# A change to a kernel

A Trainium2 kernel in raw Bass. Each change is traced through the code before it is run; then its result is given, and at the end why.

## The inputs

From the reference program:

~~~python
D_MODEL = 1024
BATCH = 1
SEQ = 256
DEPTH = 2
BLOCK = 128
MLA_HEADS = 8
MLA_NOPE = 64
MLA_ROPE = 32
MLA_V = 64
MLA_Q_RANK = 256
MLA_KV_RANK = 128
ROPE_BASE = 10000.0
CONV_CH = 256
CONV_GROUPS = 4
CONV_WIDTH = 31
SWA_HEADS = 4
SWA_KV_HEADS = 2
SWA_HEAD_DIM = 64
WINDOW = 128
MLA_OUT = MLA_HEADS * MLA_V
SWA_OUT = SWA_HEADS * SWA_HEAD_DIM
D_MIX = MLA_OUT + CONV_CH + SWA_OUT
IN_SPLITS = (MLA_Q_RANK, MLA_KV_RANK, MLA_ROPE, 2 * CONV_CH,
             SWA_HEADS * SWA_HEAD_DIM, SWA_KV_HEADS * SWA_HEAD_DIM, SWA_KV_HEADS * SWA_HEAD_DIM)
D_IN = 256 + 128 + 32 + 512 + 256 + 128 + 128
N_SUBKEYS = 128
N_EXPERTS = N_SUBKEYS * N_SUBKEYS
PEER_HEADS = 8
PEER_QDIM = 256
PEER_TOPK = 16
DN_ALPHA = (2 * DEPTH) ** 0.25
DN_BETA = (8 * DEPTH) ** -0.25
EPS = 1e-6
ADA_SCALE = 0.1
kernel_name = "hybrid_mla_conformer_swa_peer_deepnorm"
_drawn_inputs = setup_inputs
def setup_inputs(seed: int = 0) -> dict:
    key = jax.random.key(seed)
    ks = jax.random.split(key, 32)
    f32 = jnp.float32
    L, D = DEPTH, D_MODEL
    def nrm(k, shape, scale):
        return jax.random.normal(k, shape, f32) * scale
    def gain(k, shape):
        return 1.0 + 0.02 * jax.random.normal(k, shape, f32)
    return {
        "x": nrm(ks[0], (BATCH, SEQ, D), 1.0),
        "c": nrm(ks[1], (BATCH, D), 1.0),
        "w_ada": nrm(ks[2], (L, D, 6 * D), ADA_SCALE * D ** -0.5),
        "b_ada": nrm(ks[3], (L, 6 * D), 0.02),
        "w_in": nrm(ks[4], (L, D, D_IN), D ** -0.5),
        "g_q": gain(ks[5], (L, MLA_Q_RANK)),
        "w_uq": nrm(ks[6], (L, MLA_Q_RANK, MLA_HEADS * (MLA_NOPE + MLA_ROPE)), MLA_Q_RANK ** -0.5),
        "g_kv": gain(ks[7], (L, MLA_KV_RANK)),
        "w_ukv": nrm(ks[8], (L, MLA_KV_RANK, MLA_HEADS * (MLA_NOPE + MLA_V)), MLA_KV_RANK ** -0.5),
        "w_dw": nrm(ks[9], (L, CONV_WIDTH, CONV_CH), CONV_WIDTH ** -0.5),
        "b_dw": nrm(ks[10], (L, CONV_CH), 0.02),
        "g_conv": gain(ks[11], (L, CONV_CH)),
        "b_conv": nrm(ks[12], (L, CONV_CH), 0.02),
        "w_pw": nrm(ks[13], (L, CONV_CH, CONV_CH), CONV_CH ** -0.5),
        "b_pw": nrm(ks[14], (L, CONV_CH), 0.02),
        "sinks": nrm(ks[15], (L, SWA_HEADS), 1.0),
        "w_o": nrm(ks[16], (L, D_MIX, D), DN_BETA * D_MIX ** -0.5),
        "g_ln1": gain(ks[17], (L, D)),
        "b_ln1": nrm(ks[18], (L, D), 0.02),
        "w_pq": nrm(ks[19], (L, D, PEER_HEADS * PEER_QDIM), D ** -0.5),
        "sub_keys": nrm(ks[20], (L, PEER_HEADS, 2, N_SUBKEYS, PEER_QDIM // 2), (PEER_QDIM // 2) ** -0.5),
        "u_tab": nrm(ks[21], (L, N_EXPERTS, D), D ** -0.5),
        "v_tab": nrm(ks[22], (L, N_EXPERTS, D), DN_BETA),
        "g_ln2": gain(ks[23], (L, D)),
        "b_ln2": nrm(ks[24], (L, D), 0.02),
    }
def setup_inputs(seed=0):
    import zlib
    import numpy as np
    out = dict(_drawn_inputs(seed))
    spreads = {}
    factors = {'g_q': 4.278, 'g_kv': 3.329, 'g_conv': 2.699, 'b_conv': 3.123, 'sinks': 5.752}
    for name, (base, spread) in spreads.items():
        noise = np.random.default_rng([zlib.crc32(name.encode()), seed]).standard_normal(out[name].shape)
        drawn = base * np.exp(spread * noise) if base else spread * noise
        out[name] = __import__('jax').numpy.asarray(drawn.astype(out[name].dtype))
    for name, factor in factors.items():
        out[name] = (out[name] * factor).astype(out[name].dtype)
    return out
~~~

## The kernel

This version passes the check below. Parts that the changes do not touch are left out, as marked.

~~~python
import concourse.bass as bass
from concourse import mybir
from concourse.alu_op_type import AluOpType as ALU
from contextlib import ExitStack
F32 = mybir.dt.float32
U32 = mybir.dt.uint32
ACT = mybir.ActivationFunctionType
AX = mybir.AxisListType
P = 128
LAYERS = 2
D = 1024
SEQ = 256
TB = SEQ // P
KC = D // P
Q_RANK, KV_RANK, ROPE, CONV, TAPS = 256, 128, 32, 256, 31
MH, NOPE, MV = 8, 64, 64
QK = NOPE + ROPE
SH, SKV, SD = 4, 2, 64
AH = MH + SH
O_CQ, O_CKV, O_KR, O_CONV = 0, 256, 384, 416
O_QS, O_KS, O_VS = 928, 1184, 1312
D_IN = 1440
PROJ_N = D_IN // 3
CC = CONV // P
PAD = TAPS - 1
PH, PK, TOPK, NSUB = 8, 128, 16, 128
NEXP = NSUB * NSUB
GROUPS = PH * TB
ADA_N = 6 * D // GROUPS
# ... lines 30 to 44 left out
C_ONES = C_IOTA + NCAND
# ... lines 46 to 49 left out
SPAN = 4
# ... lines 51 to 56 left out
ADA_C = ADA_N // P
ADA_FIRST = 6
COLS_B = 6 * KC
GT1_ROW, SC2_ROW, SH2_ROW, GT2_ROW = range(4)
TICK = [None]
def hold(eng, sem, value):
    eng.wait_ge(sem, value)
    if not isinstance(value, int):
        eng.sem_inc(TICK[0], 1)
class Chain:
# ... lines 67 to 71 left out
    def sync(self):
        hold(self.eng, self.sem, self.base + self.n)
# ... lines 74 to 87 left out
def build(nc, x, c, w_ada, b_ada, w_in, g_q, w_uq, g_kv, w_ukv, w_dw, b_dw, g_conv, b_conv, w_pw,
          b_pw, sinks, w_o, g_ln1, b_ln1, w_pq, sub_keys, u_tab, v_tab, g_ln2, b_ln2, consts, out):
    ctx = ExitStack()
    with ctx:
        def sb(name, shape, dt=F32):
            return ctx.enter_context(nc.sbuf_tensor(name, shape, dt))
        cst = sb("cst", [P, C_END])
        win = sb("win", [P, KC * D_IN])
        ring = sb("ring", [P, UR + VR, D])
        wo = sb("wo", [P, KC * D])
        wpq = sb("wpq", [P, 2, KC * 2 * PK])
        mods = sb("mods", [P, 4, D])
# ... lines 100 to 106 stand in the diff
        skT = sb("skT", [P, 2 * PH, NSUB])
        ccol = sb("ccol", [P, KC])
# ... lines 109 to 111 left out
        wdT = sb("wdT", [P, CC, TAPS])
# ... lines 113 to 147 left out
        ones_col = cst[:, C_ONES:C_ONES + 1]
# ... lines 149 to 151 left out
        def view(t, lo, *shape):
            n = 1
            for d in shape:
                n *= d
            ap = t[:, lo:lo + n]
            if len(shape) == 2:
                return ap.rearrange("p (a b) -> p a b", a=shape[0])
            if len(shape) == 3:
                return ap.rearrange("p (a b c) -> p a b c", a=shape[0], b=shape[1])
            return ap
        def rows(ap, parts, shape):
            return ap[0:parts].rearrange("p (a b) -> p a b", a=shape)
        def over(ap, n):
            return ap.unsqueeze(1).to_broadcast([P, n, ap.shape[1]])
        def each(ap, n):
# ... lines 167 to 172 stand in the diff
        wuq = view(small, 0, 2, MH * QK)
        wukv = view(small, 1536, MH * (NOPE + MV))
        wpw = view(small, 2560, CC, CONV)
        rr = ring[:, :, :].rearrange("p s n -> p (s n)")
        proj = view(rr, 0, TB, D_IN)
        qrows = [view(rr, 2880 + t * MH * QK, MH, QK) for t in range(TB)]
        krows = [view(rr, 4416 + t * MH * QK, MH, QK) for t in range(TB)]
        vrows = [view(rr, 5952 + t * MH * MV, MH, MV) for t in range(TB)]
        pT = view(rr, 2880, AH, 2, P)
# ... lines 182 to 186 left out
        S = view(win, 5632, AH, 2 * P)
# ... lines 188 to 190 left out
        cqT = view(win, 10300, 2, SEQ)
        ckvT = view(win, 10812, SEQ)
        wdraw = view(win, 11068, CONV)
        orow, oT = h, hT
        hnT = cacc
        sk_raw = view(win, 0, 2 * PH, PK)
        eq = view(junk, 0, TOPK // 2, NCAND)
        pb = [ctx.enter_context(nc.psum_tensor(f"pb{i}", [P, 512], F32)) for i in range(8)]
        Y = [(pb[0], pb[1]), (pb[2], pb[3])]
# ... lines 200 to 217 stand in the diff
        conv_col_made conv_act conv_pw_made conv_pw_out sc_made mask_out max_ready exp_out pT_made
        pT_out o_made o_out oT_made oT_out mix_made ln1_done h2_ready h2T_made h2T_out sk_made sk_out
# ... lines 220 to 223 left out
        TICK[0] = s["tick"]
        first_in = [ctx.enter_context(nc.semaphore(f"first_in{i}")) for i in range(ADA_FIRST)]
# ... lines 226 to 229 left out
        v_flat = v_tab.rearrange("l e d -> (l e) d")
        @block.sync
# ... lines 232 to 241 stand in the diff
                sp.dma_start(wukv, w_ukv[l]).then_inc(got, 16)
                sp.dma_start(wpw, w_pw[l].rearrange("(k p) n -> p k n", p=P)).then_inc(got, 16)
                sp.dma_start(cols[:, 0:2], g_q[l].rearrange("(k p) -> p k", p=P), allow_slow_non_contiguous=True).then_inc(got, 16)
                sp.dma_start(cols[:, 2:3], g_kv[l].rearrange("(k p) -> p k", p=P), allow_slow_non_contiguous=True).then_inc(got, 16)
                for j, w in enumerate((b_dw, g_conv, b_conv, b_pw)):
                    sp.dma_start(cols[:, 3 + 2 * j:5 + 2 * j], w[l].rearrange("(k p) -> p k", p=P),
                                 allow_slow_non_contiguous=True).then_inc(got, 16)
                sp.dma_start(sinkb[:, :], sinks[l:l + 1, :].to_broadcast([P, SH])).then_inc(got, 16)
            def wpq_load(l, hd):
                src = w_pq[l].rearrange("(k p) n -> p k n", p=P)[:, :, hd * 2 * PK:(hd + 1) * 2 * PK]
                sp.dma_start(wpq_w[hd % 2], src).then_inc(s[f"wpq_in{hd % 2}"], 16)
            def ln_load(l, gain, offset):
                for j, w in enumerate((gain, offset)):
                    sp.dma_start(lnr[:, j, :], w[l:l + 1, :].to_broadcast([P, D])).then_inc(s["ln_in"], 16)
            sp.dma_start(raw_b, b_ada.rearrange("l (j p) -> (l j) p", p=P)).then_inc(s["rows_in"], 16)
            for j, w in enumerate((g_ln1, b_ln1, g_ln2, b_ln2)):
                n = LAYERS * KC
                sp.dma_start(raw_ln[j * n:(j + 1) * n, :], w.rearrange("l (k p) -> (l k) p", p=P)
                             ).then_inc(s["rows_in"], 16)
            def chunk_load(i):
# ... lines 262 to 267 stand in the diff
            sp.wait_ge(s["terms_ready"], 3)
            sp.dma_start(win_w, w_in[0].rearrange("(k p) n -> p k n", p=P)).then_inc(s["win_in"], 16)
# ... lines 270 to 321 stand in the diff
                sp.wait_ge(s["ln2_done"], TB * (LAYERS - 1) + t + 1)
                sp.dma_start(out[0, t * P:(t + 1) * P, :], xs[:, t, :]).then_inc(s["out_stored"], 16)
            sp.wait_ge(s["out_stored"], 16 * TB)
        @block.gpsimd
        def _(pool):
            asked = gained = 0
            def reciprocal_roots(lo, n, times):
                nonlocal asked
                for _ in range(times):
                    asked += 1
# ... lines 332 to 337 stand in the diff
                gained += 1
# ... lines 339 to 345 stand in the diff
                for t in range(TB):
                    pool.wait_ge(s["h2_ready"], TB * l + t + 1)
                    pool.wait_ge(s["h2T_made"], 4 * l + 2 * (t + 1))
                    gain_and_offset(t, s["ln1_done"])
                def gather_u(i, t, k):
                    hold(pool, s["u_used"], i * TOPK + (U_TURN * l + k + 1))
                    nc.gpsimd.indirect_dma_start(
                        out=ring[:, k % UR, :], out_offset=None, in_=u_flat,
                        in_offset=bass.IndirectOffsetOnAxis(ap=uidx[:, t, k:k + 1], axis=0)
# ... lines 355 to 370 left out
                pool.wait_ge(s["idx_ready"], GROUPS * l + 1)
# ... lines 372 to 374 left out
                reciprocal_roots(13, 1, TB)
                if l + 1 < LAYERS:
# ... lines 377 to 379 left out
                        gain_and_offset(t, s["ln2_done"])
        @block.scalar
# ... lines 382 to 401 stand in the diff
            nb, nl = LAYERS * COLS_B, 4 * LAYERS * KC
            copy(colT[:, 0:nb], pb[0][:, 0:nb])
            copy(colT[:, nb:nb + nl], pb[1][:, 0:nl]).then_inc(s["cols_out"], 1)
            sums_out(0)
            for l in range(LAYERS):
                act.wait_ge(s["cols_ready"], 1 if l == 0 else l + 2)
# ... lines 408 to 424 left out
                for t in range(TB):
                    cut = slice(t * P, (t + 1) * P)
                    act.wait_ge(s["sw_made"], 4 * l + 2 * t + 1)
                    copy(qsT[0:SD, :, cut], rows(pb[4 + 2 * t], SD, 4)).then_inc(s["sw_out"], 1)
                    act.wait_ge(s["sw_made"], 4 * l + 2 * t + 2)
                    copy(ksT[0:SD, :, cut], rows(pb[5 + 2 * t][:, 0:2 * P], SD, 2)).then_inc(s["sw_out"], 1)
                for t in range(TB):
                    cut = slice(t * P, (t + 1) * P)
# ... lines 433 to 438 left out
                copy(hc[:, :, PAD:PAD + SEQ], rows(pb[0], P, 2)).then_inc(s["conv_in_out"], 1)
                act.wait_ge(s["wd_made"], l + 1)
                copy(wdT[:, :, :], rows(pb[1][:, 0:2 * P], P, 2)[:, :, 0:TAPS]).then_inc(s["wd_out"], 1)
                for t in range(TB):
                    bank = pb[4:8] if t == 0 else pb[0:4]
# ... lines 444 to 447 left out
                    for n in range(2):
                        act.wait_ge(s["qkv_made"], 8 * l + 4 * t + n + 3)
                        kv = rows(bank[2 + n], P, 4)
                        copy(krows[t][:, 4 * n:4 * n + 4, 0:NOPE], kv[:, :, 0:NOPE]).then_inc(s["qkv_out"], 1)
                        copy(vrows[t][:, 4 * n:4 * n + 4, :], kv[:, :, NOPE:NOPE + MV]).then_inc(s["qkv_out"], 1)
                if l == 0:
                    sums_out(2)
                for t in range(TB):
                    bank = pb[4:8] if t == 0 else pb[0:4]
                    for n in range(4):
                        act.wait_ge(s["hq_made"], 8 * l + 4 * t + n + 1)
                        to = (qTh, kTh)[n // 2]
                        copy(to[0:QK, 4 * (n % 2):4 * (n % 2) + 4, t * P:(t + 1) * P], rows(bank[n], QK, 4)
                             ).then_inc(s["hq_out"], 1)
                for t in range(TB):
# ... lines 463 to 468 stand in the diff
                        e = f(S[:, a, lo:2 * P], S[:, a, lo:2 * P], ACT.Exp, bias=nmax[:, a:a + 1],
                              scale=MLA_SCALE if a < MH else SWA_SCALE, accum_out=rsum[:, a:a + 1])
                    e.then_inc(s["exp_out"], 1)
                    for n in range(3 if t == 0 else 6):
                        act.wait_ge(s["pT_made"], 9 * l + 3 * t + n + 1)
                        if t == 0:
                            copy(pT[:, 4 * n:4 * n + 4, 1, :], rows(pb[n], P, 4)).then_inc(s["pT_out"], 1)
# ... lines 476 to 479 left out
                for b in range(4):
                    act.wait_ge(s["oT_made"], 4 * l + b + 1)
                    t, n = b // 2, b % 2
                    cut = slice(t * P, (t + 1) * P)
# ... lines 484 to 496 left out
                e.then_inc(s["conv_pw_out"], 1)
# ... lines 498 to 503 stand in the diff
                def query_out(g):
                    hold(act, s["q_made"], g + (GROUPS * l + 1))
                    copy(qrow[:, :], Q_BANK[:, 0:2 * PK]).then_inc(s["q_out"], 1)
                    hold(act, s["qT_made"], g + (GROUPS * l + 1))
                    copy(qT2[:, :, :], rows(QS_BANK[:, 0:2 * P], P, 2)).then_inc(s["qT_out"], 1)
                def scores_out(g, t):
                    hold(act, s["s_made"], g + (GROUPS * l + 1))
                    copy(sc[:, t, :, :], rows(QS_BANK[:, 2 * P:4 * P], P, 2)).then_inc(s["s_out"], 1)
# ... lines 512 to 524 left out
                def body(it, i, j, last):
                    t = j % TB
                    hold(act, s["coef_ready"], i + (GROUPS * l + 1))
                    asks = not (last and j + 3 >= SPAN)
# ... lines 529 to 532 left out
                    if asks:
                        hold(act, s["idx_ready"], i + (GROUPS * l + 2))
                        scores_out(i + 3, (j + 3) % TB)
                    diagonals(i, t, (13,))
# ... lines 537 to 544 stand in the diff
                    t = g % TB
                    if g < TB:
                        for half in range(2):
                            act.wait_ge(s["h2T_made"], 4 * l + 2 * t + half + 1)
                            for k in range(4):
                                kk = 4 * half + k
                                e = f(hT[:, kk, t * P:(t + 1) * P], pb[2 * t + half][:, k * P:(k + 1) * P],
# ... lines 552 to 554 left out
                    if g == 2:
                        act.wait_ge(s["idx_ready"], GROUPS * l + 1)
                    scores_out(g, t)
                rows_out(l, GT2_ROW, ADA_BANK)
# ... lines 559 to 564 stand in the diff
            v = nc.vector
            chain = Chain(dve, s["dve_chain"])
            roots = [0]
            def layer_norm(t, src_bank, gate, done):
                xt, ht = xs[:, t, :], h[:, t, :]
                for n in range(2):
                    cut = slice(n * 512, (n + 1) * 512)
                    chain(v.scalar_tensor_tensor(ht[:, cut], gate[:, cut], 1.0, src_bank[n][:, :],
# ... lines 573 to 583 left out
            def gain_and_offset(to, t, gain, offset, done):
                chain(v.tensor_tensor(to[:, t, :], xs[:, t, :], gain, ALU.mult))
                chain.sync()
                v.tensor_tensor(to[:, t, :], to[:, t, :], offset, ALU.add).then_inc(done, 1)
# ... lines 588 to 591 left out
            def ln_cols(which, l):
                lo = LAYERS * COLS_B + (which * LAYERS + l) * KC
# ... lines 594 to 602 left out
            def norm_stats(src, n):
# ... lines 604 to 609 left out
                v.tensor_scalar(stat[:, 13:14], stat[:, 13:14], EPS, None, ALU.add).then_inc(s["var_ready"], 1)
                roots[0] += 1
                dve.wait_ge(s["root_out"], roots[0])
            def terms(i):
                if i < ADA_FIRST:
                    dve.wait_ge(first_in[i], 16)
                else:
                    dve.wait_ge(s[f"ada_in{i % 2}"], 16 * ((i - ADA_FIRST) // 2 + 1))
                if i >= 4:
                    dve.wait_ge(s["ada_made"], i - 3)
                w, place = ada_tile(i), terms_place(i)
                for k in range(KC):
                    if k == 0:
                        e = v.tensor_scalar(place, w[:, k, :], ccol[:, k:k + 1], None, ALU.mult)
                    else:
                        chain.sync()
                        e = v.scalar_tensor_tensor(place, w[:, k, :], ccol[:, k:k + 1], place, ALU.mult, ALU.add)
                    if k < KC - 1:
                        chain(e)
                    else:
                        e.then_inc(s["terms_ready"], 1)
            dve.wait_ge(s["consts_in"], 16)
            dve.wait_ge(s["cs_ready"], 1)
            for i in range(ADA_FIRST):
                terms(i)
# ... lines 635 to 641 stand in the diff
                    dve.wait_ge(s["cols_ready"], 1)
                for t in range(TB):
                    dve.wait_ge(s["hT_made"], 4 * l + 2 * t + 2)
                    for k in range(4, KC):
                        e = v.tensor_scalar(hT[:, k, t * P:(t + 1) * P], pb[2 * t + 1][:, (k - 4) * P:(k - 3) * P],
                                            mcol(l, SC1, k), mcol(l, SH1, k), ALU.mult, ALU.add)
# ... lines 648 to 682 left out
                a_ = proj[:, :, O_CONV:O_CONV + CONV]
# ... lines 684 to 688 left out
                half = ROPE // 2
                for t in range(TB):
# ... lines 691 to 711 left out
                    v.tensor_tensor(q2, tmp[2], tmp[3], ALU.add).then_inc(s["rope_ready"], 1)
                    dve.wait_ge(s["rope_ready"], TB * l + t + 1)
                def taps(k0, k1):
                    for k in range(k0, k1):
                        for n in range(CC):
                            src = hc[:, n, k:k + SEQ]
                            if k == 0:
                                chain(v.tensor_scalar(cacc[:, n, :], src, wdT[:, n, 0:1], cols[:, 3 + n:4 + n],
                                                      ALU.mult, ALU.add))
                            else:
                                chain(v.scalar_tensor_tensor(cacc[:, n, :], src, wdT[:, n, k:k + 1],
                                                             cacc[:, n, :], ALU.mult, ALU.add))
                        chain.sync()
# ... lines 725 to 731 stand in the diff
                    for n in range(3 if t == 0 else 6):
                        dve.wait_ge(s["sc_made"], 9 * l + 3 * t + n + 1)
                        if t == 0:
                            e = v.tensor_tensor(S[:, 4 * n:4 * n + 4, P:2 * P], rows(pb[n], P, 4),
                                                over(own_mask, 4), ALU.add)
# ... lines 737 to 744 left out
                    chain(v.tensor_scalar(nmax[:, 0:MH], rowmax[:, 0:MH], -MLA_SCALE, None, ALU.mult))
                    chain(v.scalar_tensor_tensor(rowmax[:, MH:AH], rowmax[:, MH:AH], SWA_SCALE, sinkb[:, :],
                                                 ALU.mult, ALU.max))
                    chain.sync()
# ... lines 749 to 757 stand in the diff
                    chain(v.reciprocal(rinv[:, t, :], rsum[:, :]))
                    chain.sync()
                    dve.wait_ge(s["o_made"], TB * l + t + 1)
                    chain(v.tensor_tensor(rows(orow[:, t, 0:512], P, MH), rows(pb[0], P, MH),
                                          each(rinv[:, t, 0:MH], MV), ALU.mult))
                    v.tensor_tensor(rows(orow[:, t, 512:768], P, SH), rows(pb[1][:, 0:256], P, SH),
# ... lines 764 to 770 stand in the diff
                dve.wait_ge(s["conv_row_made"], l + 1)
                for t in range(TB):
                    norm_stats(pb[7][:, t * CONV:(t + 1) * CONV], CONV)
                    chain(v.tensor_scalar(crow[:, t, :], pb[7][:, t * CONV:(t + 1) * CONV], stat[:, 12:13],
                                          stat[:, 13:14], ALU.subtract, ALU.mult))
                    chain.sync()
                dve.sem_inc(s["conv_norm"], 1)
# ... lines 778 to 780 left out
                for t in range(TB):
                    dve.wait_ge(s["mix_made"], TB * l + t + 1)
                    bank = pb[2 * t:2 * t + 2]
                    dve.wait_ge(s["rep_out"], 4 * l + GT1_ROW + 1)
                    layer_norm(t, bank, mods[:, GT1_ROW, :], s["hn_ready"])
                    dve.wait_ge(s["hn_ready"], TB * l + t + 1)
                    dve.wait_ge(s["rep_out"], 4 * l + SH2_ROW + 1)
                    gain_and_offset(h, t, mods[:, SC2_ROW, :], mods[:, SH2_ROW, :], s["h2_ready"])
                def picks(g, t, part):
# ... lines 790 to 825 left out
                    elif part < 7:
                        lo = (part - 5) * (TOPK // 2)
                        cut = slice(lo, lo + TOPK // 2)
# ... lines 829 to 835 left out
                def pairs(to, of):
                    lo = 0
# ... lines 838 to 841 left out
                def product(g, t, k):
                    uses = TOPK // UR
                    hold(dve, u_in[k % UR], (g * uses) * 16 + 16 * (GROUPS * uses * l + k // UR + 1))
                    v.scalar_tensor_tensor(ring[:, k % UR, :], ring[:, k % UR, :], 1.0, h[:, t, :], ALU.mult,
                                           ALU.mult, accum_out=dots[:, t, k:k + 1]).then_inc(s["u_used"], 1)
                def coefficients(g, t):
# ... lines 848 to 851 left out
                    v.scalar_tensor_tensor(coef[:, t, :], gel[:, t, :], ginv[:, t:t + 1], gexp[:, t, :],
                                           ALU.mult, ALU.mult).then_inc(s["coef_ready"], 1)
# ... lines 854 to 868 left out
                dve.sem_inc(s["u_used"], UR)
                dve.wait_ge(s["idx_ready"], GROUPS * l + 1)
# ... lines 871 to 876 left out
                retrieval_loop(dve, body, chain, DVE_STEPS)
# ... lines 878 to 884 stand in the diff
                    dve.sem_inc(s["cols_ready"], 1)
                else:
                    dve.wait_ge(s["ln_in"], 64 * (l + 1))
                for t in range(TB):
                    dve.wait_ge(s["y_made"], TB * l + t + 1)
                    if l + 1 < LAYERS:
                        layer_norm(t, Y[t], mods[:, GT2_ROW, :], s["xn_ready"])
                        dve.wait_ge(s["xn_ready"], TB * l + t + 1)
                    else:
                        layer_norm(t, Y[t], mods[:, GT2_ROW, :], None)
                        gain_and_offset(xs, t, lnr[:, 0, :], lnr[:, 1, :], s["ln2_done"])
        @block.tensor
# ... lines 897 to 912 stand in the diff
                    pe.wait_ge(s["terms_ready"], i + 1)
                    for m in range(ADA_C):
                        col = (i - batch[0]) * ADA_C + m
                        e = mm(bank[:, col:col + 1], terms_place(i)[:, m * P:(m + 1) * P], ones_col, start=True, stop=True)
                    e.then_inc(s["ada_made"], 1)
            def spread(l, part, of, banks):
                for k in range(KC):
                    e = mm(banks[k // 4][:, (k % 4) * P:(k % 4 + 1) * P], mcol(l, of, k).to_broadcast([P, P]), ident,
                           start=True, stop=True)
                e.then_inc(s["rep_made"], 1)
            pe.wait_ge(s["consts_in"], 16)
            pe.wait_ge(s["rows_in"], 16 * 5)
            tr(pb[0][:, 0:LAYERS * COLS_B], raw_b, ident[0:LAYERS * COLS_B, 0:LAYERS * COLS_B])
            n = 4 * LAYERS * KC
            tr(pb[1][:, 0:n], raw_ln, ident[0:n, 0:n]).then_inc(s["cols_made"], 1)
            sums(range(ADA_FIRST))
            pe.wait_ge(s["cols_out"], 1)
            for l in range(LAYERS):
                for b in range(4):
                    t, half = b // 2, b % 2
                    if l == 0:
                        pe.wait_ge(s["x_in"], 16)
                    else:
                        pe.wait_ge(s["xn_ready"], TB * (l - 1) + t + 1)
                    for k in range(4):
                        kk = 4 * half + k
# ... lines 939 to 945 stand in the diff
                    pe.wait_ge(s["hTd_out"], TB * l + (t + 1 if b < 4 else TB))
                    to = pb[(4 + b) % 8 if b < 4 else b - 4][:, 0:PROJ_N]
                    for k in range(KC):
                        e = mm(to, hT[:, k, t * P:(t + 1) * P], win_w[:, k, n * PROJ_N:(n + 1) * PROJ_N],
                               start=k == 0, stop=k == KC - 1)
# ... lines 951 to 964 left out
                    e.then_inc(s["sw_made"], 1)
# ... lines 966 to 972 stand in the diff
                pe.wait_ge(s["glu_ready"], l + 1)
# ... lines 974 to 984 left out
                for t in range(TB):
                    bank = pb[4:8] if t == 0 else pb[0:4]
                    cut = slice(t * P, (t + 1) * P)
# ... lines 988 to 995 left out
                    for n in range(2):
                        mm(bank[2 + n][:, :], ckvT[:, cut], wukv[:, n * 512:(n + 1) * 512], start=True, stop=True
                           ).then_inc(s["qkv_made"], 1)
                if l == 0:
                    pe.wait_ge(s["qkv_out"], 6)
                    sums(sums_behind_qkv)
                for t in range(TB):
                    bank = pb[4:8] if t == 0 else pb[0:4]
                    pe.wait_ge(s["qkv_out"], 12 * l + 6 * (t + 1))
# ... lines 1005 to 1011 stand in the diff
                        e.then_inc(s["hq_made"], 1)
                def scores(t, a, to):
# ... lines 1014 to 1016 left out
                    return mm(to, q_[:, t * P:(t + 1) * P], k_[:, 0:n], start=True, stop=True)
# ... lines 1018 to 1032 left out
                def outputs(t):
                    for a in range(AH):
                        to = pb[0][:, a * MV:(a + 1) * MV] if a < MH else pb[1][:, (a - MH) * SD:(a - MH + 1) * SD]
# ... lines 1036 to 1043 left out
                for n in range(4, 6):
                    to = pb[7] if n == 4 else pb[2]
                    for a in range(2):
                        e = scores(1, 2 * n + a, to[:, a * 2 * P:(a + 1) * 2 * P])
                    e.then_inc(s["sc_made"], 1)
# ... lines 1049 to 1055 stand in the diff
                    for a in range(2):
                        for kb in range(2):
                            e = tr(to[:, (2 * a + kb) * P:(2 * a + kb + 1) * P], S[:, 2 * n + a, kb * P:(kb + 1) * P], ident)
# ... lines 1059 to 1067 left out
                for t in range(TB):
                    for n in range(6):
                        to = pb[3 + 2 * t] if n < 4 else pb[4 + 2 * t]
# ... lines 1071 to 1079 left out
                pe.wait_ge(s["wo_in"], 16 * (l + 1))
# ... lines 1081 to 1095 left out
                pe.wait_ge(s["cols_ready"], l + 2)
                spread(l, GT1_ROW, GT1, pb[5:7])
                pe.wait_ge(s["conv_pw_out"], l + 1)
                for n in range(2):
                    e = output_product(0, n, of_conv, last=True)
                e.then_inc(s["mix_made"], 1)
                output_product(1, 0, range(KC), first=True, last=True)
                spread(l, SC2_ROW, SC2, (pb[4], pb[7]))
# ... lines 1104 to 1109 stand in the diff
                    for k in range(4):
                        e = tr(pb[4 + b][:, k * P:(k + 1) * P], sk_raw[:, 4 * b + k, :], ident)
                    e.then_inc(s["sk_made"], 1)
                pe.wait_ge(s["sk_out"], 4 * (l + 1))
                def query_products(g, t, slot, turn, ks):
                    if ks[0] == 0:
                        hold(pe, s[f"wpq_in{slot}"], turn)
# ... lines 1117 to 1142 left out
                def body(it, i, j, last):
                    t = j % TB
                    asks = not (last and j + 3 >= SPAN)
                    hd = (j + 3) // TB
                    for k in range(TOPK):
                        if asks and 4 <= k < 8:
                            query_products(i + 3, (j + 3) % TB, hd % 2,
                                           it * 16 + 16 * (PH // 2 * l + (j + 3) // SPAN + 1),
                                           range(2 * k - 8, 2 * k - 6))
                        weigh(i, t, k)
                        if asks and k == 8:
# ... lines 1154 to 1163 stand in the diff
                        e.then_inc(s["y_made"], 1)
                for g in range(3):
                    t = g % TB
                    if g < TB:
                        pe.wait_ge(s["hn_ready"], TB * l + t + 1)
                        for half in range(2):
                            for k in range(4):
                                kk = 4 * half + k
                                e = tr(pb[2 * t + half][:, k * P:(k + 1) * P], xs[:, t, kk * P:(kk + 1) * P], ident)
                            e.then_inc(s["h2T_made"], 1)
                        pe.wait_ge(s["h2T_out"], 4 * l + 2 * (t + 1))
                    query_products(g, t, (g // TB) % 2, 16 * (PH // 2 * l + 1), range(KC))
                    query_transposes(g)
                    query_scores(g, g // TB)
                for t in range(TB):
                    for n in range(2):
# ... lines 1180 to 1185 stand in the diff
    k = np.zeros((P, C_END), np.float32)
    i, j = np.arange(P)[:, None], np.arange(P)[None, :]
# ... lines 1188 to 1192 left out
    half = ROPE // 2
# ... lines 1194 to 1222 left out
~~~

## The check

Each version is built for the chip and then run in the instruction-level simulator with its race detector on. The run must end, and the outputs must be finite and agree with the reference within bounds. A version can fail by a data race, a semaphore race, a deadlock, NaN or inf, wrong values, a read of memory that it has not written, or a refusal by the build. The simulator fills memory that was never written with NaN and refuses most reads of bytes that still belong to an earlier tile.

## Change 1, to the kernel above

~~~diff
--- before.py
+++ after.py
@@ -100,7 +100,7 @@
         modc = sb("modc", [P, LAYERS, COLS_B])
         colT = sb("colT", [P, LAYERS * (COLS_B + 4 * KC)])
         lift = sb("lift", [P, KC])
-        lnr = sb("lnr", [P, 2, D])
+        lnr3 = sb("lnr3", [P, 3, D])
         xs = sb("xs", [P, TB, D])
         h = sb("h", [P, TB, D])
         hT = sb("hT", [P, KC, SEQ])
@@ -167,6 +167,7 @@
             return ap.unsqueeze(2).to_broadcast([P, ap.shape[1], n])
         win_w = view(win, 0, KC, D_IN)
         wo_w = view(wo, 0, KC, D)
+        lnr = lnr3[:, 0:2, :]
         ada_w = [view(wo, t * KC * ADA_N, KC, ADA_N) for t in range(2)]
         wpq_w = [wpq[:, t, :].rearrange("p (k n) -> p k n", k=KC) for t in range(2)]
         small = wpq[:, :, :].rearrange("p s n -> p (s n)")
@@ -200,18 +201,25 @@
         Q_BANK, QS_BANK, ADA_BANK = pb[4], pb[5], (pb[6], pb[7])
         def mcol(l, part, k):
             return modc[:, l, part * KC + k:part * KC + k + 1]
-        def ada_bank(j):
-            return ADA_BANK[j % 2][:, 0:ADA_C]
         sum_batches = [(range(ADA_FIRST), pb[6]), (range(6, 13), pb[2]), (range(13, 15), pb[7]), (range(15, 16), pb[0])]
         sums_behind_projection = {1: (6,), 2: (7, 8), 3: (9,), 4: (10,), 5: (11, 12)}
         sums_behind_qkv, sums_behind_scores = (13, 14), (15,)
+        POOL_CHUNKS, POOL_BATCH = 10, 7
+        IN_SPAN = POOL_CHUNKS + 2
         def ada_tile(i):
             lo = KC * ADA_N
             return (view(win, 0, KC, ADA_N), view(win, lo, KC, ADA_N), view(win, 2 * lo, KC, ADA_N),
                     view(rr, 0, KC, ADA_N), view(rr, lo, KC, ADA_N))[i] if i < 5 else ada_w[i % 2]
+        def pool_tile(i):
+            tiles = (view(lnr3[:, :, :].rearrange("p a n -> p (a n)"), 0, KC, ADA_N), ada_w[0], ada_w[1])
+            return tiles[(i - 1) % 3 if i else 0]
+        def pool_place(i):
+            if i < POOL_BATCH:
+                return mods[:, :, :].rearrange("p a n -> p (a n)")[:, i * ADA_N:(i + 1) * ADA_N]
+            return view(rr, 6976 + (i - POOL_BATCH) * ADA_N, ADA_N)
         def terms_place(i):
             return h[:, i % 2, (i // 2 % 2) * 512:(i // 2 % 2) * 512 + ADA_N]
-        names = """tick dve_chain consts_in c_in x_in cs_ready rows_in cols_made cols_out cols_ready ada_in0 ada_in1 ada_made terms_ready
+        names = """tick dve_chain consts_in c_in x_in cs_ready rows_in cols_made cols_out cols_ready ada_in0 ada_in1 ada_made terms_ready pool_terms pool_chain pool_in0 pool_in1 pool_in2 pool_made pool_out late_in0 late_in1 late_made late_out
         ada_out xn_ready hTd_out hn_ready rep_made rep_out win_in small_in wo_in ln_in skr_in wdr_in hT_made hT_out proj_made
         proj_out sw_made sw_out rms_ready glu_sig glu_ready cn_made cn_out qkv_made qkv_out rope_ready
         hq_made hq_out conv_in_made conv_in_out wd_made wd_out conv_ready conv_row_made conv_norm
@@ -232,10 +240,6 @@
         def _(sp):
             sp.dma_start(cst[:, :], consts).then_inc(s["consts_in"], 16)
             sp.dma_start(ccol[:, :], c.rearrange("b (k p) -> p (b k)", p=P), allow_slow_non_contiguous=True).then_inc(s["c_in"], 16)
-            def ada_load(l, i, slot):
-                cut = bass.ds(i * ADA_N, ADA_N)
-                sp.dma_start(ada_w[slot], w_ada[l].rearrange("(k p) n -> p k n", p=P)[:, :, cut]
-                             ).then_inc(s[f"ada_in{slot}"], 16)
             def load_small(l):
                 got = s["small_in"]
                 sp.dma_start(wuq, w_uq[l].rearrange("(k p) n -> p k n", p=P)).then_inc(got, 16)
@@ -262,6 +266,11 @@
                 got = first_in[i] if i < ADA_FIRST else s[f"ada_in{i % 2}"]
                 sp.dma_start(ada_tile(i), w_ada[0].rearrange("(k p) n -> p k n", p=P)[:, :, i * ADA_N:(i + 1) * ADA_N]
                              ).then_inc(got, 16)
+            def next_load(i, to, got):
+                sp.dma_start(to, w_ada[1].rearrange("(k p) n -> p k n", p=P)[:, :, i * ADA_N:(i + 1) * ADA_N]
+                             ).then_inc(got, 16)
+            def pool_load(i):
+                next_load(i, pool_tile(i), s[f"pool_in{i % 3}"])
             for i in range(ADA_FIRST):
                 chunk_load(i)
             sp.dma_start(xs[:, :, :], x[0].rearrange("(t p) d -> p t d", p=P)).then_inc(s["x_in"], 16)
@@ -270,52 +279,54 @@
             for i in (ADA_FIRST, ADA_FIRST + 1):
                 sp.wait_ge(s["terms_ready"], ADA_FIRST)
                 chunk_load(i)
+            pool_load(0)
             for l in range(LAYERS):
                 if l:
                     sp.wait_ge(s["s_made"], GROUPS * l)
                 load_small(l)
                 if l:
-                    sp.wait_ge(s["ada_made"], GROUPS * (l + 1))
                     sp.dma_start(wo_w, w_o[l].rearrange("(k p) n -> p k n", p=P)).then_inc(s["wo_in"], 16)
                 else:
-                    for i in range(ADA_FIRST + 2, GROUPS - 2):
+                    for i in range(ADA_FIRST + 2, GROUPS):
                         sp.wait_ge(s["terms_ready"], i - 1)
                         chunk_load(i)
+                        if i == 11:
+                            sp.wait_ge(s["pool_terms"], 1)
+                            pool_load(1)
                 sp.wait_ge(s["proj_made"], 3 * TB * (l + 1))
                 sp.dma_start(wdraw[0:TAPS, :], w_dw[l]).then_inc(s["wdr_in"], 16)
                 if l == 0:
-                    for i in range(GROUPS - 2, GROUPS):
-                        sp.wait_ge(s["terms_ready"], i - 1)
-                        chunk_load(i)
+                    for i in range(2, POOL_CHUNKS):
+                        if i < 4:
+                            sp.wait_ge(s["terms_ready"], GROUPS - 3 + i)
+                        else:
+                            sp.wait_ge(s["pool_terms"], i - 2)
+                        pool_load(i)
+                    sp.wait_ge(s["pool_terms"], POOL_CHUNKS)
                 else:
                     sp.wait_ge(s["ln2_done"], TB * l)
+                if l == 0:
+                    sp.dma_start(wo_w, w_o[l].rearrange("(k p) n -> p k n", p=P)).then_inc(s["wo_in"], 16)
                 ln_load(l, g_ln1, b_ln1)
                 sp.wait_ge(s["sc_made"], 9 * (l + 1))
                 sp.dma_start(sk_raw, sub_keys[l].rearrange("h q n d -> n (h q) d")).then_inc(s["skr_in"], 16)
-                if l == 0:
-                    sp.wait_ge(s["terms_ready"], GROUPS)
-                    sp.dma_start(wo_w, w_o[l].rearrange("(k p) n -> p k n", p=P)).then_inc(s["wo_in"], 16)
                 sp.wait_ge(s["mix_made"], TB * (l + 1))
                 for hd in range(2):
                     wpq_load(l, hd)
                 ahead = l + 1 < LAYERS
                 if ahead:
-                    for j in range(2):
-                        ada_load(l + 1, j, j)
+                    for i in range(POOL_CHUNKS, IN_SPAN):
+                        next_load(i, ada_w[i % 2], s[f"late_in{i % 2}"])
                 for hd in range(2, PH):
                     sp.wait_ge(s["q_made"], GROUPS * l + TB * (hd - 1))
                     wpq_load(l, hd)
                     if hd == 2:
                         sp.wait_ge(s["ln1_done"], TB * (l + 1))
                         ln_load(l, g_ln2, b_ln2)
-                    if ahead:
-                        for i in (2 * hd - 2, 2 * hd - 1):
-                            sp.wait_ge(s["ada_made"], GROUPS * (l + 1) + i - 1)
-                            ada_load(l + 1, i, i % 2)
                 if ahead:
-                    for i in (GROUPS - 2, GROUPS - 1):
-                        sp.wait_ge(s["ada_made"], GROUPS * (l + 1) + i - 1)
-                        ada_load(l + 1, i, i % 2)
+                    for i in range(IN_SPAN, GROUPS):
+                        sp.wait_ge(s["late_made"], i - POOL_CHUNKS - 1)
+                        next_load(i, ada_w[i % 2], s[f"late_in{i % 2}"])
                     sp.wait_ge(s["sk_made"], 4 * (l + 1))
                     sp.dma_start(win_w, w_in[l + 1].rearrange("(k p) n -> p k n", p=P)).then_inc(s["win_in"], 16)
             for t in range(TB):
@@ -332,6 +343,20 @@
                     pool.wait_ge(s["var_ready"], asked)
                     nc.gpsimd.tensor_tensor(stat[:, lo:lo + n], stat[:, lo:lo + n],
                                             cst[:, C_HALF:C_HALF + n], ALU.pow).then_inc(s["root_out"], 1)
+            chained = 0
+            def terms(i):
+                nonlocal chained
+                pool.wait_ge(s[f"pool_in{i % 3}"], 16 * (i // 3 + 1))
+                w = pool_tile(i)
+                half, quarter = KC // 2, KC // 4
+                c_each = ccol[:, :].unsqueeze(2).to_broadcast([P, KC, ADA_N])
+                for to, a_, b_, op in ((w, w, c_each, ALU.mult),
+                                       (w[:, 0:half], w[:, 0:half], w[:, half:KC], ALU.add),
+                                       (w[:, 0:quarter], w[:, 0:quarter], w[:, quarter:half], ALU.add)):
+                    nc.gpsimd.tensor_tensor(to, a_, b_, op).then_inc(s["pool_chain"], 1)
+                    chained += 1
+                    pool.wait_ge(s["pool_chain"], chained)
+                nc.gpsimd.tensor_tensor(pool_place(i), w[:, 0, :], w[:, 1, :], ALU.add).then_inc(s["pool_terms"], 1)
             def gain_and_offset(t, done):
                 nonlocal gained
                 nc.gpsimd.tensor_tensor(xs[:, t, :], xs[:, t, :], lnr[:, 0, :], ALU.mult).then_inc(s["gained"], 1)
@@ -339,7 +364,14 @@
                 pool.wait_ge(s["gained"], gained)
                 nc.gpsimd.tensor_tensor(xs[:, t, :], xs[:, t, :], lnr[:, 1, :], ALU.add).then_inc(done, 1)
             for l in range(LAYERS):
-                reciprocal_roots(0, 2, TB)
+                reciprocal_roots(0, 2, 1)
+                if l == 0:
+                    pool.wait_ge(s["cs_ready"], 1)
+                    terms(0)
+                reciprocal_roots(0, 2, 1)
+                if l == 0:
+                    for i in range(1, POOL_CHUNKS):
+                        terms(i)
                 reciprocal_roots(13, 1, TB)
                 reciprocal_roots(13, 1, TB)
                 pool.wait_ge(s["ln_in"], 64 * l + 32)
@@ -382,20 +414,23 @@
         def _(act):
             copy = nc.scalar.copy
             f = nc.scalar.activation
-            def ada_out(l, i, bank):
-                hold(act, s["ada_made"], i + (GROUPS * l + 1))
-                copy(modc[:, l, bass.ds(i * ADA_C, ADA_C)], bank).then_inc(s["ada_out"], 1)
             def sums_out(n):
                 chunks, bank = sum_batches[n]
                 act.wait_ge(s["ada_made"], chunks[-1] + 1)
                 lo, m = chunks[0] * ADA_C, len(chunks) * ADA_C
                 copy(modc[:, 0, lo:lo + m], bank[:, 0:m]).then_inc(s["ada_out"], len(chunks))
+            def pool_sums_out(n, bank):
+                lo, hi = ((0, POOL_BATCH), (POOL_BATCH, POOL_CHUNKS))[n]
+                act.wait_ge(s["pool_made"], n + 1)
+                copy(modc[:, 1, lo * ADA_C:hi * ADA_C], bank[:, 0:(hi - lo) * ADA_C]).then_inc(s["pool_out"], 1)
+            def late_out(i):
+                act.wait_ge(s["late_made"], i - POOL_CHUNKS + 1)
+                copy(modc[:, 1, i * ADA_C:(i + 1) * ADA_C], ADA_BANK[i % 2][:, 0:ADA_C]).then_inc(s["late_out"], 1)
             def rows_out(l, part, banks):
                 act.wait_ge(s["rep_made"], 4 * l + part + 1)
                 for n in range(2):
                     e = copy(mods[:, part, n * 512:(n + 1) * 512], banks[n][:, :])
                 e.then_inc(s["rep_out"], 1)
-            act.sem_inc(s["ada_out"], 2)
             act.wait_ge(s["c_in"], 16)
             f(ccol[:, :], ccol[:, :], ACT.Silu).then_inc(s["cs_ready"], 1)
             act.wait_ge(s["cols_made"], 1)
@@ -463,6 +498,7 @@
                     lo = P if t == 0 else 0
                     if l == 0 and t == 1:
                         sums_out(3)
+                        pool_sums_out(0, pb[1])
                     act.wait_ge(s["max_ready"], TB * l + t + 1)
                     f(sinkd[:, :], sinkd[:, :], ACT.Exp)
                     for a in range(AH):
@@ -498,6 +534,8 @@
                 rows_out(l, GT1_ROW, pb[5:7])
                 rows_out(l, SC2_ROW, (pb[4], pb[7]))
                 rows_out(l, SH2_ROW, pb[5:7])
+                if l == 0:
+                    pool_sums_out(1, pb[1])
                 for b in range(4):
                     act.wait_ge(s["sk_made"], 4 * l + b + 1)
                     copy(skT[:, 4 * b:4 * b + 4, :], rows(pb[4 + b], P, 4)).then_inc(s["sk_out"], 1)
@@ -537,8 +575,8 @@
                     if not (last and j + 2 >= SPAN):
                         gate_exp(i + 2, t)
                     diagonals(i, t, (14, 15))
-                    if l + 1 < LAYERS:
-                        ada_out(l + 1, i, ada_bank(j))
+                    if last and l == 0:
+                        late_out(IN_SPAN + j)
                     if not (last and j + 1 >= SPAN):
                         gelu(i + 1, (j + 1) % TB)
                 for g in range(3):
@@ -559,6 +597,9 @@
                 gate_exp(0, 0)
                 gate_exp(1, 1)
                 gelu(0, 0)
+                if l == 0:
+                    for i in range(POOL_CHUNKS, IN_SPAN):
+                        late_out(i)
                 retrieval_loop(act, body)
         @block.vector
         def _(dve):
@@ -635,7 +676,7 @@
             dve.wait_ge(s["cols_out"], 1)
             for l in range(LAYERS):
                 if l == 0:
-                    dve.wait_ge(s["ada_out"], 2 + ADA_FIRST)
+                    dve.wait_ge(s["ada_out"], ADA_FIRST)
                     add_offsets(0, 0, ADA_FIRST * ADA_C)
                     first = modc[:, 0, SC1 * KC:(SC1 + 1) * KC]
                     v.tensor_scalar(first, first, 1.0, None, ALU.add).then_inc(s["cols_ready"], 1)
@@ -725,7 +766,9 @@
                 dve.wait_ge(s["conv_in_out"], l + 1)
                 dve.wait_ge(s["wd_out"], l + 1)
                 dve.wait_ge(s["small_in"], 16 * SMALL_LOADS * (l + 1))
-                taps(0, 16)
+                if l == 0:
+                    terms(15)
+                taps(0, 6)
                 for t in range(TB):
                     if t:
                         dve.wait_ge(s["pT_made"], 9 * l + 3)
@@ -749,9 +792,7 @@
                     chain(v.tensor_scalar(nmax[:, MH:AH], rowmax[:, MH:AH], -1.0, None, ALU.mult))
                     v.tensor_tensor(sinkd[:, :], sinkb[:, :], rowmax[:, MH:AH], ALU.subtract
                                     ).then_inc(s["max_ready"], 1)
-                    taps(16 if t == 0 else 24, 24 if t == 0 else TAPS)
-                    if l == 0 and t == 0:
-                        terms(15)
+                    taps(6 if t == 0 else 19, 19 if t == 0 else TAPS)
                     dve.wait_ge(s["exp_out"], TB * l + t + 1)
                     chain(v.tensor_tensor(rsum[:, MH:AH], rsum[:, MH:AH], sinkd[:, :], ALU.add))
                     chain.sync()
@@ -764,7 +805,7 @@
                                     each(rinv[:, t, MH:AH], SD), ALU.mult).then_inc(s["o_out"], 1)
                 chain.sync()
                 if l == 0:
-                    dve.wait_ge(s["ada_out"], 2 + GROUPS)
+                    dve.wait_ge(s["ada_out"], GROUPS)
                     add_offsets(0, ADA_FIRST * ADA_C, COLS_B)
                     fold(0, SC2, SH2, ln_cols(0, 0), ln_cols(1, 0))
                     dve.sem_inc(s["cols_ready"], 1)
@@ -878,7 +919,8 @@
                 dve.wait_ge(s["ln1_done"], TB * (l + 1))
                 dve.wait_ge(s["rep_out"], 4 * l + GT2_ROW + 1)
                 if l + 1 < LAYERS:
-                    dve.wait_ge(s["ada_out"], 2 + GROUPS * (l + 2))
+                    dve.wait_ge(s["pool_out"], 2)
+                    dve.wait_ge(s["late_out"], GROUPS - POOL_CHUNKS)
                     add_offsets(l + 1, 0, COLS_B)
                     fold(l + 1, SC1, SH1, ln_cols(2, l), ln_cols(3, l))
                     fold(l + 1, SC2, SH2, ln_cols(0, l + 1), ln_cols(1, l + 1))
@@ -897,16 +939,22 @@
         def _(pe):
             mm = nc.tensor.matmul
             tr = nc.tensor.transpose
-            def ada(l, i, j, turn, to, ms):
-                if ms[0] == 0:
-                    hold(pe, s[f"ada_in{j % 2}"], turn)
-                    hold(pe, s["ada_out"], i + (GROUPS * l + 1))
-                for m in ms:
+            def late(i):
+                pe.wait_ge(s[f"late_in{i % 2}"], 16 * ((i - POOL_CHUNKS) // 2 + 1))
+                if i >= IN_SPAN:
+                    pe.wait_ge(s["late_out"], i - POOL_CHUNKS - 1)
+                for m in range(ADA_C):
                     for k in range(KC):
-                        e = mm(to[:, m:m + 1], ada_w[j % 2][:, k, m * P:(m + 1) * P], ccol[:, k:k + 1],
+                        e = mm(ADA_BANK[i % 2][:, m:m + 1], ada_w[i % 2][:, k, m * P:(m + 1) * P], ccol[:, k:k + 1],
                                start=k == 0, stop=k == KC - 1)
-                if ms[-1] == ADA_C - 1:
-                    e.then_inc(s["ada_made"], 1)
+                e.then_inc(s["late_made"], 1)
+            def pool_sums(chunks, bank):
+                pe.wait_ge(s["pool_terms"], chunks[-1] + 1)
+                for q in chunks:
+                    for m in range(ADA_C):
+                        col = (q - chunks[0]) * ADA_C + m
+                        e = mm(bank[:, col:col + 1], pool_place(q)[:, m * P:(m + 1) * P], ones_col, start=True, stop=True)
+                e.then_inc(s["pool_made"], 1)
             def sums(chunks):
                 for i in chunks:
                     batch, bank = next(b for b in sum_batches if i in b[0])
@@ -939,7 +987,8 @@
                         e = tr(pb[b][:, k * P:(k + 1) * P], xs[:, t, kk * P:(kk + 1) * P], ident)
                     e.then_inc(s["hT_made"], 1)
                 pe.wait_ge(s["win_in"], 16 * (l + 1))
-                pe.wait_ge(s["ada_out"], 2 + (GROUPS * (l + 1) if l else ADA_FIRST))
+                if l == 0:
+                    pe.wait_ge(s["ada_out"], ADA_FIRST)
                 for b in range(6):
                     t, n = b // 3, b % 3
                     pe.wait_ge(s["hT_out"], TB * l + (t + 1 if b < 4 else TB))
@@ -966,7 +1015,7 @@
                 for t in range(TB):
                     pe.wait_ge(s["rms_ready"], TB * l + t + 1)
                     if l == 0 and t == 0:
-                        pe.wait_ge(s["ada_out"], 3 + sum_batches[1][0][-1])
+                        pe.wait_ge(s["ada_out"], 1 + sum_batches[1][0][-1])
                     for n in range(3):
                         e = tr(pb[2 + t][:, n * P:(n + 1) * P], proj[:, t, n * P:(n + 1) * P], ident)
                     e.then_inc(s["cn_made"], 1)
@@ -1005,7 +1054,7 @@
                     pe.wait_ge(s["rope_ready"], TB * l + t + 1)
                     for n in range(4):
                         if l == 0 and t == 0 and n == 3:
-                            pe.wait_ge(s["ada_out"], 3 + sums_behind_qkv[-1])
+                            pe.wait_ge(s["ada_out"], 1 + sums_behind_qkv[-1])
                         src = (qrows, krows)[n // 2][t]
                         for a in range(4):
                             e = tr(bank[n][0:QK, a * P:(a + 1) * P], src[:, 4 * (n % 2) + a, :], ident)
@@ -1049,7 +1098,8 @@
                 if l == 0:
                     pe.wait_ge(s["o_out"], 1)
                     sums(sums_behind_scores)
-                    pe.wait_ge(s["ada_out"], 2 + GROUPS)
+                    pool_sums(range(POOL_BATCH), pb[1])
+                    pe.wait_ge(s["pool_out"], 1)
                 pe.wait_ge(s["exp_out"], TB * (l + 1))
                 for n in range(6):
                     to = pb[3 + n] if n < 5 else pb[2]
@@ -1104,6 +1154,9 @@
                 pe.wait_ge(s["rep_out"], 4 * l + GT1_ROW + 1)
                 spread(l, SH2_ROW, SH2, pb[5:7])
                 output_product(1, 1, range(KC), first=True, last=True).then_inc(s["mix_made"], 1)
+                if l == 0:
+                    pe.wait_ge(s["hn_ready"], 1)
+                    pool_sums(range(POOL_BATCH, POOL_CHUNKS), pb[1])
                 pe.wait_ge(s["skr_in"], 16 * (l + 1))
                 pe.wait_ge(s["rep_out"], 4 * l + SH2_ROW + 1)
                 for b in range(4):
@@ -1154,10 +1207,8 @@
                             query_transposes(i + 3)
                         if asks and k == 9:
                             query_scores(i + 3, it * (SPAN // TB) + hd)
-                        if l + 1 < LAYERS and k in (10, 11, 12):
-                            ada(l + 1, i, j, it * (SPAN // 2 * 16) +
-                                16 * (GROUPS // 2 * (l + 1) - ADA_FIRST // 2 + j // 2 + 1),
-                                ada_bank(j), range(k - 10, k - 9))
+                        if last and l == 0 and k == 11:
+                            late(IN_SPAN + j)
                     if last and j >= SPAN - TB:
                         for n in range(2):
                             e = mm(Y[t][n][:, :], zero_row, any_row, start=False, stop=True)
@@ -1180,6 +1231,9 @@
                         e = mm(Y[t][n][:, :], zero_row, any_row, start=True, stop=False)
                 spread(l, GT2_ROW, GT2, ADA_BANK)
                 pe.wait_ge(s["rep_out"], 4 * l + GT2_ROW + 1)
+                if l == 0:
+                    for i in range(POOL_CHUNKS, IN_SPAN):
+                        late(i)
                 pe.sem_inc(s["v_used"], VR)
                 retrieval_loop(pe, body)
 def shape_constants(np):
~~~

### Trace

1. Diff, in order.
 - `lnr` becomes `lnr3` [P,3,D], with `lnr` the first two rows.
 - `ada_bank` goes. `pool_tile`, `pool_place`, `IN_SPAN` and the semaphores pool_* and late_* arrive.
 - SP: `ada_load` goes and `next_load`/`pool_load` arrive. The waits before the `wo_w` loads and the late chunks change.
 - Pool: `terms(i)` for layer 1's chunks 0..9.
 - ACT: `pool_sums_out` and `late_out` replace `ada_out`. The initial increment of 2 goes.
 - DVE: `terms(15)` moves up, the taps are re-split, and the waits drop the 2.
 - PE: `late` and `pool_sums` replace `ada`. The batches go to pb[1] and `ADA_BANK`.

2. Sizes. ADA_N = 6144/16 = 384 and ADA_C = 3, so one chunk tile is 8*384 = 3072 floats. `lnr3` has 3*1024 = 3072, an exact fit. `ada_w[0]` is columns 0..3071 of `wo` and `ada_w[1]` is 3072..6143; `wo_w` covers 0..8191 of the same tensor. Growth is 4 KiB per partition; the total cannot be formed because `UR`, `VR` and other allocations are not printed.

3. Are the Pool tiles reused too early? Chunks 0 and 1 use `lnr3`, 2 uses `ada_w[0]`, 3 uses `ada_w[1]`, 4 uses `lnr3`, and 9 uses `ada_w[1]`. Load 1 waits `pool_terms` 1. Load 2 waits `terms_ready` 15, so chunk 14 is consumed. Load 3 waits 16, so chunk 15 is consumed. Load 4 waits `pool_terms` 2, covering chunk 1; load 9 waits 7, covering chunk 6. Each `pool_in` semaphore has its previous load consumed before the next: load 3 on `pool_in0` follows chunk 0, and load 6 follows `pool_terms` 4. Layer 0's `wo_w` and `ln_load` follow `pool_terms` 10. These reuses are ordered.

4. Is the Pool arithmetic ordered? Each of the first three `tensor_tensor` operations increments `pool_chain` and Pool waits for it. The last writes `pool_place` and increments `pool_terms`. All operands are in SBUF. The sums fold 8 to 4 to 2 to 1, which equals the sum over k. `ccol` has its Silu after `cs_ready`. The arithmetic closes.

5. Where do the results lie? Chunks 0..6 take `mods` columns 0..2687. Chunks 7..9 take `rr` 6976..8127, and `vrows` ends at 5952+1024 = 6976. PE reads the `mods` part in the first `pool_sums` before it runs `spread(l, GT1_ROW...)`, whose copy is what first writes `mods`. PE reads the `rr` part before the query scores, which the scores-to-index chain precedes ring gathers with. The printed lines give no overlap.

6. Could SP and Pool block each other? At chunk 11 SP waits `pool_terms` 1, so load 12 waits for Pool's `terms(0)`, which sits after one root request. If DVE ran `terms(12)` ahead of its first root request (`var_ready`), that would cycle. DVE lines 648 to 682 are left out, so the place of `terms(12)` is not decided here. Later on, `terms(15)` has its load issued before SP's `proj_made` wait. It permits load 3 and then Pool chunks through 6 before PE's first `pool_sums` needs `pool_terms` 7. The visible part has no cycle.

7. PSUM bank pb[1], first batch: PE waits `o_out` 1, so DVE has read outputs(0). It writes 21 columns, then waits `pool_out` 1, and only later overwrites the bank. ACT reaches that copy after `sums_out(3)`, which PE has already fed. Second batch: `hn_ready` 1 means layer norm of t=0 has read pb[0:2]. ACT's `pool_sums_out(1, ...)` precedes its `sk_out` copies, and PE waits `sk_out` 4 before retransposing into pb[1]. Both orders hold.

8. Late chunks. Loads 10 and 11 follow `mix_made` 2, so layer 0 no longer needs `wo`. Load 12 waits `late_made` 1, 13 waits 2, 14 waits 3, and 15 waits 15-10-1 = 4. The last means chunks 10, 11, 12 and 13 have been read. PE runs `late(IN_SPAN + j)` at k == 11 of the last trip: j=0 gives 12, j=1 gives 13, j=2 gives 14, j=3 gives 15. Slot reuse within this group closes, and so do the bank turns: `late(12)` waits `late_out` 1 and `late(15)` waits 4.

9. What protects chunks 14 and 15 from the next writer of `wo`? At the end of l=0 SP issues `next_load(15, ada_w[1], ...)`, waits `sk_made` 4 (met before the retrieval loop), and issues the `win_w` load. At l=1 it waits `s_made` 16. The layer's final `query_scores` is for g=15, asked by `i + 3` at i=12, j=0, k=9. That is earlier than `late(12)` at k=11, so the wait is already met when SP arrives. `load_small(1)` holds only DMA starts. Then comes `sp.dma_start(wo_w, w_o[l]...)` for l=1.

10. The old line before that DMA, `sp.wait_ge(s["ada_made"], GROUPS * (l + 1))`, is removed, with no `late_made` 6 in its place. SP's strongest knowledge is `late_made` 4. Chunk 15's DMA into `ada_w[1]` has no completion wait on SP, and chunk 14's `late_made` 5 is not awaited either.

11. Does another route order them? Queue order does not: the Trainium skill's DMA page ("Two DMAs through the same engine are not ordered") says a later DMA on the same queue is not ordered after an earlier one's write, and that the completion semaphore is the ordering available. PE's reads of `ada_w[0]` in `late(14)` and `ada_w[1]` in `late(15)` come two and three bodies after `late(12)`, each behind 16 `weigh` calls or so. SP has no wait tied to either. So the `wo_w` write over columns 0..6143 meets both the chunk 15 load (write on write) and the PE reads (write on read). Nothing on any schedule separates them. On a real timing, layer 1's columns for chunks 14 and 15 could also be filled from `w_o`.

12. Remaining places. The dropped `ada_out` wait of 2 matches the removed `sem_inc(..., 2)`: 1+12 = 13, 1+14 = 15, and 16 for all. DVE's final waits `pool_out` 2 and `late_out` 6 cover all 16 layer-1 chunks. PE's l=1 projection follows `hT_out`, which traces back to `cols_ready` on ACT. The taps cover 0..6, 6..19, 19..31.

13. Weighing: the unordered rewrite of `wo` at the start of layer 1 is certain from printed lines. The possible cycle at chunk 12 depends on left-out lines and has no visible support. The expected first failure is a data race in SBUF tensor `wo`, between layer 1's `wo_w` load and the load or matmul reads of chunks 14 and 15.

Verdict before the run: it fails with a data race (chance of passing: 4 in 100).

### Result

The version failed with a data race.

~~~text
RaceCondition: Single-core race (core 0)
WRITE(wo) without proper synchronization with prior op WRITE(wo) that updates late_in1 to 48, but this WRITE only waited on late_in1 >= 32. Both are SDMA packets (numbered per (queue, engine) ring, over the whole run, in the order their producers registered them): prior is packets on HWDGE queue of SP (qSPDynamicHW) engines 0,1,2,3,4,5,6,7,8,9,10,11,12,13,14,15 (#65 on engine 0); current is packets on HWDGE queue of SP (qSPDynamicHW) engines 0,1,2,3,4,5,6,7,8,9,10,11,12,13,14,15 (#77 on engine 0): same ring (engine 0), but no packet from #65 up to (not including) #77 carries DMB or WB, and a b [cut]
Prior Instruction I-152 :  SP DMACopy wait:S[late_made]>=4 out=[dt.float32@wo_set+3072:[[8192, 128], [384, 8], [1, 384]]] in=[dt.float32@in_w_ada_set+6297216:[[6144, 128], [786432, 8], [1, 384]]] queue=qSPDynamicHW mode=Copy oob_is_err=True cce_op=AluOpType.bypass single_packet=False ant_dge_precooked=True  update:S[late_in1]+=16
Current Instruction I-166 :  SP DMACopy out=[dt.float32@wo_set:[[8192, 128], [1024, 8], [1, 1024]]] in=[dt.float32@in_w_o_set+1048576:[[1024, 128], [131072, 8], [1, 1024]]] queue=qSPDynamicHW mode=Copy oob_is_err=True cce_op=AluOpType.bypass single_packet=False ant_dge_precooked=True  update:S[wo_in]+=16
~~~

## Trying a fix

Steps 9 to 11 found this fault. I-166 is layer 1's `wo_w` load; I-152 is chunk 15's `next_load` into `wo` at 3072, issued after `late_made` 4. It raises `late_in1` to 48, while SP's knowledge stops at 32. The removed `ada_made` wait needs its `late_made` 6 counterpart.

~~~diff
--- before.py
+++ after.py
@@ -286,4 +286,5 @@
                 load_small(l)
                 if l:
+                    sp.wait_ge(s["late_made"], GROUPS - POOL_CHUNKS)
                     sp.dma_start(wo_w, w_o[l].rearrange("(k p) n -> p k n", p=P)).then_inc(s["wo_in"], 16)
                 else:
~~~

PE raises `late_made` to 6 only after `late(15)`, which waits for `late_in1` 48 and follows `late(14)` with `late_in0` 48. The wait therefore covers both loads and all matmul reads of `wo`. SP has already issued chunk 15, so no cycle is visible. The PSUM turn into layer 1 closes through `late_out` 6, `cols_ready` and `hT_out`. What remains is a second fault in layer 1 hidden by this stop, or wrong values; neither shows in the printed lines. Chance of passing: 86 in 100.

The patched version passed the check.

The pass confirms that the added wait cures the fault: the last two chunks are loaded and read before `wo` is rewritten. It adds no order beyond that need, except that the single DMA's columns 6144..8191, which no chunk uses, wait too. Nothing of the change is given up. The forecast's PSUM turn through `hT_out` leans on left-out lines. The patched version was not run on a chip.

## Why change 1 failed

The deciding rule is on the Trainium skill's DMA page: a later DMA on the same ring is not ordered after an earlier one's write, and the completion semaphore is the ordering available. Before the change, `sp.wait_ge(s["ada_made"], GROUPS * (l + 1))` gave it: at l=1 it asked for 32, which PE reached only after it had waited for all 16 layer 1 chunks and read them. A chip is exposed too, with wrong layer 1 modulation or a damaged `wo_w` possible (not run).

The trace in hindsight. The forecast before the first run was right, and steps 9 to 11 decided it. Step 6 left the place of `terms(12)` open because its lines are left out; the patched version's pass settles that no cycle stops the run there. The same pass settles step 2's unformed space total. Step 5's closing of the `rr` part leaned on index-chain lines that are left out.

To carry over. When a rework renames the semaphore behind a shared buffer and drops the old full-count wait, compute the highest count the issuing engine still knows before the next DMA overwrites that buffer; its last slot-reuse wait can fall short of the final chunks, and sharing a DMA queue does not make up the difference.
